# A change to a kernel

A Trainium2 kernel in raw Bass. Each change is traced through the code before it is run; then its result is given, and at the end why.

## The inputs

From the reference program:

~~~python
D_MODEL = 1024
BATCH = 1
SEQ = 512
DEPTH = 2
GRID_W = 64
CTX_LEN = 256
N_MIXERS = 2
HEAD_DIM = 64
N_Q_HEADS = D_MODEL // HEAD_DIM
N_KV_HEADS = N_Q_HEADS // 4
GQA_GROUP = N_Q_HEADS // N_KV_HEADS
Q_DIM = N_Q_HEADS * HEAD_DIM
KV_DIM = N_KV_HEADS * HEAD_DIM
WINDOW = 128
ATTN_BLOCK = 128
ROPE_THETA = 10000.0
ROPE_AXIS_DIM = HEAD_DIM // 2
CONV_WIDTH = 3
D_FF_DENSE = 2816
N_EXPERTS = 8
TOP_K = 2
D_FF_EXPERT = 3584
MOE_BLOCK = 128
LN_EPS = 1e-5
MASK_VALUE = -1e30
DEEPNORM_ALPHA = (2 * DEPTH) ** 0.25
DEEPNORM_BETA = (8 * DEPTH) ** -0.25
N_ATTN_LAYERS = (DEPTH + N_MIXERS - 1) // N_MIXERS
N_CONV_LAYERS = DEPTH // N_MIXERS
N_DENSE_LAYERS = (DEPTH + 1) // 2
N_MOE_LAYERS = DEPTH // 2
kernel_name = 'hybrid_window_gqa_shortconv_moe_dit'
_drawn_inputs = setup_inputs
def setup_inputs(seed: int = 0) -> dict:
    key = jax.random.key(seed)
    ks = jax.random.split(key, 22)
    D = D_MODEL
    def nrm(k, shape, scale):
        return jax.random.normal(k, shape, jnp.float32) * scale
    return {
        'x': nrm(ks[0], (BATCH, SEQ, D), 1.0),
        'c': nrm(ks[1], (BATCH, D), 1.0),
        'ctx': nrm(ks[2], (BATCH, CTX_LEN, D), 1.0),
        'c_ctx': nrm(ks[3], (D,), 1.0),
        'w_mod': nrm(ks[4], (DEPTH, D, 6 * D), 0.5 * D ** -0.5),
        'b_mod': nrm(ks[5], (DEPTH, 6 * D), 0.01),
        'ln_g': 1.0 + nrm(ks[6], (DEPTH, 2, D), 0.02),
        'ln_b': nrm(ks[7], (DEPTH, 2, D), 0.02),
        'attn_w_qkv': nrm(ks[8], (N_ATTN_LAYERS, D, Q_DIM + 2 * KV_DIM), D ** -0.5),
        'attn_w_o': nrm(ks[9], (N_ATTN_LAYERS, Q_DIM, D), Q_DIM ** -0.5 * DEEPNORM_BETA),
        'attn_sink': nrm(ks[10], (N_ATTN_LAYERS, N_Q_HEADS), 0.5),
        'conv_w_in': nrm(ks[11], (N_CONV_LAYERS, D, 3 * D), D ** -0.5),
        'conv_w': nrm(ks[12], (N_CONV_LAYERS, CONV_WIDTH, D), CONV_WIDTH ** -0.5),
        'conv_w_out': nrm(ks[13], (N_CONV_LAYERS, D, D), D ** -0.5 * DEEPNORM_BETA),
        'ffn_w1': nrm(ks[14], (N_DENSE_LAYERS, D, D_FF_DENSE), D ** -0.5),
        'ffn_w3': nrm(ks[15], (N_DENSE_LAYERS, D, D_FF_DENSE), D ** -0.5),
        'ffn_w2': nrm(ks[16], (N_DENSE_LAYERS, D_FF_DENSE, D), D_FF_DENSE ** -0.5 * DEEPNORM_BETA),
        'moe_router': nrm(ks[17], (N_MOE_LAYERS, D, N_EXPERTS), D ** -0.5),
        'moe_w1': nrm(ks[18], (N_MOE_LAYERS, N_EXPERTS, D, D_FF_EXPERT), D ** -0.5),
        'moe_w3': nrm(ks[19], (N_MOE_LAYERS, N_EXPERTS, D, D_FF_EXPERT), D ** -0.5),
        'moe_w2': nrm(ks[20], (N_MOE_LAYERS, N_EXPERTS, D_FF_EXPERT, D), D_FF_EXPERT ** -0.5 * DEEPNORM_BETA),
    }
def setup_inputs(seed=0):
    import zlib
    import numpy as np
    out = dict(_drawn_inputs(seed))
    spreads = {}
    factors = {'ctx': 6.689, 'c_ctx': 3.238, 'b_mod': 6.411, 'attn_sink': 64.0}
    for name, (base, spread) in spreads.items():
        noise = np.random.default_rng([zlib.crc32(name.encode()), seed]).standard_normal(out[name].shape)
        drawn = base * np.exp(spread * noise) if base else spread * noise
        out[name] = __import__('jax').numpy.asarray(drawn.astype(out[name].dtype))
    for name, factor in factors.items():
        out[name] = (out[name] * factor).astype(out[name].dtype)
    return out
~~~

## The kernel

This version passes the check below. Parts that the changes do not touch are left out, as marked.

~~~python
from contextlib import ExitStack, contextmanager
import concourse.bass as bass
from concourse import mybir
F32 = mybir.dt.float32
F32R = mybir.dt.float32r
I32 = mybir.dt.int32
U32 = mybir.dt.uint32
ALU = mybir.AluOpType
ACT = mybir.ActivationFunctionType
AX = mybir.AxisListType
P = 128
D = 1024
KD = D // P
T = 512
CTX = 256
HD = 64
NH = 16
NKV = 4
FF = 2816
NE = 8
FE = 3584
UNIT = 2048
BLK = 128
NBLK = T // BLK
WIN = 3 * BLK
NKEY = CTX + WIN
FF_PARTS = (8, 6, 8)
GROUPS = FE // 512
# ... lines 29 to 34 stand in the diff
SCALE = HD ** -0.5
MASKED = -1e30
DOWN6 = ([0, 1], [2, 3, 4], [5, 6, 7])
NPAIR = NBLK * NH // 2
# ... lines 39 to 50 left out
MOD_A = 8
MOD_E = 12
MOD_B = 4
N_MODB = 7
MOD_AT = {"dn0": 0, "up1": 1, "dn1": 2, "up2": 3, "up2b": 4, "co": 5}
SM = {}
# ... lines 57 to 59 left out
    SM[_n] = (_o, _o + _w)
# ... lines 61 to 63 left out
N_RC = 272
class Turns:
    def __init__(self):
        self.at, self.levels = {}, []
    def n(self, key):
        v = self.at.get(key, 0) + 1
        self.at[key] = v
        for i, per in self.levels:
            if per.get(key):
                v = i * per[key] + v
        return v
    def skip(self, key, k):
        self.at[key] = self.at.get(key, 0) + k
# ... lines 77 to 80 left out
    def loop(self, eng, count, per, start=0):
        before = dict(self.at)
# ... lines 83 to 91 left out
def program(nc, small, xT_in, ctxT_in, rope, maskin, rconst, lnrow, w_mod, w_pre, w_moe, out):
    with ExitStack() as ctx:
        def sem(name):
            return ctx.enter_context(nc.semaphore(name))
        base = 16512
        limit = 229344
        cur = [base]
        def put(name, shape, dt, at=None):
            size = 4
            for s in shape[1:]:
                size *= s
            off = cur[0] if at is None else at
            t = nc.alloc_sbuf_tensor_at(name, shape, dt, offset=off)
            if at is None:
                cur[0] += size
                assert cur[0] <= limit, (name, cur[0])
# ... lines 108 to 114 stand in the diff
        LO = [put(f"lo{i}", [P, UNIT], F32R) for i in range(3)]
        o_xz = cur[0]
        XZ = put("xz", [P, KD, T], F32)
        o_ah = cur[0]
# ... lines 119 to 125 stand in the diff
        SILC = put("silc", [P, KD, 2], F32)
        IDR = put("idr", [P, P], F32R)
        NRM = put("nrm", [P, NH], F32)
        NM = put("nm", [P, NH], F32)
# ... lines 130 to 134 left out
        cur[0] = (cur[0] + 63) // 64 * 64
        r2 = cur[0]
# ... lines 137 to 174 left out
        XTH = put("xth", [P, KD, CAP], F32R, o_xz)
        XTL = put("xtl", [P, KD, CAP], F32R, o_xz + 8192)
        XR = put("xr", [P, 4, D], F32, r2)
        RAW += [put(f"raw{i}", [P, UNIT], F32, r2 + 16384 + 8192 * (i - 4)) for i in (4, 5)]
        XG = put("xg", [P, 2, D], F32, r2 + 32768)
        HH = put("hh", [P, 2, CAP], F32R, r2 + 40960)
        HL = put("hl", [P, 2, CAP], F32R, r2 + 43008)
        SE = put("se", [P, 2, CAP], F32, r2 + 45056)
        HE = put("he", [P, 2, CAP], F32, r2 + 47104)
# ... lines 184 to 189 left out
        RT = put("rt", [P, N_RC], F32, r2 + 45088)
# ... lines 191 to 207 left out
        OH = put("oh", [P, 2, 4, NE], F32, o + 1504)
        MM = put("mm", [P, 4, NE], F32, o + 1760)
        DD = put("dd", [P, 4, 4], F32, o + 1888)
        PB = put("pb", [P, 4, NE], F32, o + 1952)
        PT1 = put("pt1", [P, 4, NE], F32, o + 2080)
        DF = put("df", [P, 2, 4], F32, o + 2208)
# ... lines 214 to 219 stand in the diff
        GA = put("ga", [P, 2, 4], F32, o + 32)
        RI = put("ri", [P, 16], I32, o + 64)
        assert o + 128 <= limit
        LNR = put("lnr", [P, 2, D], F32, base)
        G2R = put("g2r", [P, D], F32, base + 8192)
        DG = put("dg", [P, KD, P], F32, base + 12288)
        YG = [[put(f"yg{i}{c}", [P, D], F32, base + 16384 + 8192 * i + 4096 * c) for c in range(2)] for i in range(4)]
        ZF = [put(f"zf{i}", [P, D], F32, base + 49152 + 4096 * i) for i in range(4)]
        JUNK = [put(f"junk{i}", [P, D], F32, base + 65536 + 8704 * i) for i in range(2)]
        DGA = put("dga", [P, 8, P], F32, base + 69632)
        ST = put("st", [P, 2, 4], F32, base + 73728)
        STV = put("stv", [P, 4], F32, base + 73760)
        STR = put("str", [P, 4], F32, base + 73792)
# ... lines 233 to 239 stand in the diff
        raw_used = [sem(f"raw_used{i}") for i in range(6)]
        hi_ready = [sem(f"hi_ready{i}") for i in range(6)]
        unit_done = [sem(f"unit_done{i}") for i in range(3)]
        pair_free = [sem(f"pair_free{i}") for i in range(3)]
# ... lines 244 to 261 left out
            "first_half_done", "part_done", "rstd_ready", "shift_ready", "norm_rows", "u_ready", "xn_ready", "t_ready"))
        sg_ready, f_ready, fh_ready, fl_ready = map(sem, ("silu_ready", "f_ready", "fh_ready", "fl_ready"))
        cs_ready, yc_ready = sem("cs_ready"), sem("yc_ready")
        mask_ready, pos_full, gate_in, gate_exp = map(sem, ("choice_ready", "pos_full", "gate_in", "gate_exp"))
# ... lines 266 to 272 stand in the diff
        se_ready, he_ready, hh_ready, hl_ready = map(sem, ("se_ready", "he_ready", "hh_ready", "hl_ready"))
        up_done = [sem("up_first_done"), sem("up_second_done")]
        y_full, ys_a, ys_b, ys_free, y_out = map(sem, ("y_full", "ys_a", "ys_b", "ys_free", "y_out"))
# ... lines 276 to 284 left out
        ident = sm("ident")
        mean_w = sm("mean")
        bmod = sm("bmod").rearrange("p (v t) -> p v t", v=2)
# ... lines 288 to 302 left out
        def ring_per(svs):
            per = {}
            for r in svs:
# ... lines 306 to 312 stand in the diff
                 5: LO5[:].rearrange("p (k n) -> p k n", k=KD)}
        RAW_TURN = {("raw", r): 1 for r in range(6)}
        XT_ORDER = (0, 1, 3, 2)
# ... lines 316 to 354 left out
        def attention_act(act, first_done):
            act.preload_act_table(ACT.Exp)
            for s in range(1, NPAIR + 4):
                p = s - 2
                if 0 <= p < NPAIR:
# ... lines 360 to 362 left out
                    act.activation(PTS[p % 2][:, 0:4, :], turned(0, 4), ACT.Copy).then_inc(pta_ready, 1)
# ... lines 364 to 376 left out
                if q % 2 and q >= 3 and (q - 3) // 2 < NPAIR // 2:
# ... lines 378 to 380 left out
                    act.activation(RROW[t % 2][:], rows_view(), ACT.Copy).then_inc(rrow_ready, 1)
                if s % 2 and s >= 5:
                    t = (s - 5) // 2
                    act.wait_ge(nt_ready, t + 1)
                    act.activation(AH[batch_at(t)], NT[t % 2][:], ACT.Copy).then_inc(oh_ready, 1)
        def attention_dve(dve, tn, late):
# ... lines 387 to 389 left out
            for s in range(NPAIR + 4):
# ... lines 391 to 397 left out
                if s % 2 == 0 and s >= 4 and s // 2 - 2 < NPAIR // 2:
# ... lines 399 to 402 left out
                    dve.tensor_tensor(NT[t % 2][:], out2, RROW[t % 2][:], ALU.mult).then_inc(nt_ready, 1)
# ... lines 404 to 427 left out
        def attention_pe(pe, second_done):
# ... lines 429 to 431 left out
            def scores(s):
# ... lines 433 to 435 left out
                first, last = win[0] * BLK, (win[-1] + 1) * BLK
                def part(f, c, n, keys):
                    rows_ = slice(HD * f, HD * f + HD)
# ... lines 439 to 466 left out
            def row_sums(t):
                pe.wait_ge(rs_ready, t + 1)
                for q in range(2):
                    for f in range(2):
                        h = batch_cols(t).start + 2 * q + f
                        ins = pe.matmul(PSF[HD * f:HD * f + HD, ROWS_AT + q * BLK:ROWS_AT + (q + 1) * BLK],
                                        RS[:, h:h + 1].to_broadcast([P, HD]), ident, start=True, stop=True,
                                        skip_group_check=True, tile_position=(0, HD * f))
# ... lines 475 to 482 left out
            def values(p, chunks):
                b, kp, n = p // 8, p % 8 // 4, n_keys(p)
                for c in chunks:
                    for f in range(2):
# ... lines 487 to 489 left out
                        ins = pe.matmul(PS[HD * f:HD * f + HD, 7, (p % 2) * BLK:(p % 2 + 1) * BLK], v,
                                        PTS[p % 2][:, n * f + c, :], start=(c == 0), stop=(c == n - 1),
                                        skip_group_check=True, tile_position=(0, HD * f))
# ... lines 493 to 531 left out
        def _(sp):
            t = Turns()
            sp.dma_start(SMALL[:], small).then_inc(small_in, 16)
            def load(slot, src):
                sp.wait_ge(raw_used[slot], t.n(("raw", slot)))
                sp.dma_start(RAW[slot][:], src).then_inc(raw_loaded[slot], 16)
# ... lines 538 to 540 left out
            sp.dma_start(CX[:], ctxT_in).then_inc(cxin, 16)
            sp.dma_start(XZ[:], xT_in).then_inc(xin, 16)
            sp.dma_start(MASKF[:], maskin[:, 1, :]).then_inc(mask_in, 16)
            load(1, w_pre[1])
            sp.dma_start(COS[:], rope[:, 0:T]).then_inc(rope_in, 16)
            sp.dma_start(SIN[:], rope[:, T:2 * T]).then_inc(rope_in, 16)
# ... lines 547 to 552 left out
            for name, count, svs in PLAN[2:]:
# ... lines 554 to 559 left out
                else:
                    for j, r in enumerate(svs):
                        load(r, w_pre[u0 + j])
                u0 += count * units
            t.skip(("raw", 3), 1)
            def unit(i):
                return w_moe[bass.ds(i, 1), :, :].rearrange("o p n -> (o p) n") if not isinstance(i, int) else w_moe[i]
# ... lines 567 to 585 stand in the diff
            n_over = sp.value_load(RI[0:1, 11:12], min_val=0, max_val=MAX_OVER)
            with sp.If(n_over > 0):
                with t.loop(sp, n_over, times(RAW_TURN, GROUPS)) as x:
                    e = sp.value_load(RI[0:1, bass.ds(x + 8, 1)], min_val=0, max_val=NE - 1)
                    first_units(e * (6 * GROUPS), (0, 1, 2, 3, 4))
                    with t.loop(sp, GROUPS - 1, RAW_TURN) as g:
                        next_units(e * (6 * GROUPS) + g * 6)
                    load(WHERE[5][0], unit(e * (6 * GROUPS) + (6 * GROUPS - 1)))
            sp.wait_ge(raw_used[WHERE[5][0]], n_over * GROUPS + last_used)
            sp.dma_start(LNR[:], lnrow.rearrange("p (a n) -> p a n", a=2)).then_inc(lnr_in, 16)
            outv = out[0].rearrange("(t p) d -> t p d", p=P)
            for i in range(4):
                sp.wait_ge(out_ready, i + 1)
                sp.dma_start(outv[i], ZF[i][:]).then_inc(out_done, 16)
            sp.wait_ge(out_done, 64)
        @block.gpsimd
        def _(pool):
# ... lines 603 to 605 left out
            with pool.Fori(0, N_ROWS // P) as a:
                pool.dma_start(xg_d[bass.ds(a * P, P), :].rearrange("p (b n) -> p b n", b=2), zeros).then_inc(zeroed, 16)
            with pool.Fori(NE * CAP // P, N_ROWS // P) as a:
                pool.dma_start(yg_d[bass.ds(a * P, P), :].rearrange("p (b n) -> p b n", b=2), zeros).then_inc(zeroed, 16)
            pool.wait_ge(zeroed, ALL_ZEROED)
            pool.wait_ge(ol_ready, 4 * NBLK)
            pool.dma_start(RT[:], rconst).then_inc(rc_in, 16)
# ... lines 613 to 618 left out
            pool.wait_ge(raw_used[3], 1 + 2 + MOD_E // 2)
# ... lines 620 to 622 left out
            for u in range(n_units):
                n, slot = u // MOD_B, u % (2 * MOD_B)
# ... lines 625 to 628 left out
                pool.tensor_tensor(w, w, silc, ALU.mult).then_inc(pool_step, 1)
# ... lines 630 to 634 left out
                pool.tensor_tensor(MSB[:, slot:slot + 1, :], w[:, 0:1, :], w[:, 1:2, :], ALU.add).then_inc(pool_step, 1)
# ... lines 636 to 638 left out
                pool.sem_inc(mod_sums, 1)
            pool.sem_inc(raw_used[3], 1)
            pool.wait_ge(dest_ready, 1)
            for i in range(4):
                pool.wait_ge(ht_ready, i + 1)
                for c in range(2):
                    pool.indirect_dma_start(xg_d[:, :], bass.IndirectOffsetOnAxis(ap=DI[:, c, i:i + 1], axis=0),
                                            HT[:, i, :], None).then_inc(scattered, 16)
            pool.wait_ge(scattered, 16 * 8)
# ... lines 648 to 659 stand in the diff
            with pool.Fori(0, NE - 1) as e:
# ... lines 661 to 678 stand in the diff
            t = Turns()
            def full_split(r, h):
                act.wait_ge(raw_loaded[r], t.n(("raw", r)) * 16)
                act.wait_ge(unit_done[h], t.n(("hs", h)))
                act.activation(HI[h][:], RAW[r][:], ACT.Copy).then_inc(hi_ready[h], 1)
            def done(h):
                act.wait_ge(unit_done[h], t.n(("ud", h)) + 1)
            for s in raw_used:
                act.sem_inc(s, 1)
# ... lines 688 to 693 stand in the diff
            act.sem_inc(ys_a, 1)
            act.wait_ge(small_in, 16)
            act.activation(SILC[:].rearrange("p k v -> p (k v)"), sm("cc"), ACT.Silu)
            act.wait_ge(silp_zero, 1)
            act.activation(SILP[:, :, 0:2], sm("cc").rearrange("p (k v) -> p k v", v=2), ACT.Silu).then_inc(silc_ready, 1)
            act.activation(IDR[:], ident, ACT.Copy).then_inc(idr_ready, 1)
            def mod_row(p):
                act.wait_ge(raw_used[2 * (p % 2) + 1], 2 + p // 2)
                act.activation(MP[p][:], PS[:, p, :], ACT.Copy).then_inc(mrow_ready, 1)
# ... lines 703 to 707 left out
            def mod_part(e):
                act.wait_ge(raw_used[3], 4 + e)
                act.wait_ge(mod_full, 1)
                act.activation(MP[e][:], PS[:, 6, :], ACT.Copy).then_inc(mrow_ready, 1)
# ... lines 712 to 725 left out
            for k in range(KD):
                act.activation(XZ[:, k, :], XZ[:, k, :], ACT.Copy, scale=ALPHA).then_inc(alpha_done, 1)
# ... lines 728 to 730 left out
            act.activation(MASK[:], MASKF[:], ACT.Copy).then_inc(idr_ready, 1)
# ... lines 732 to 737 left out
            def modulated(stage, h, k):
# ... lines 739 to 745 left out
                act.activation(AH[:, k, at], TMP[k % 2][:, at], ACT.Copy).then_inc(ah_ready, 1)
# ... lines 747 to 766 left out
            def high(j):
                r, h = WHERE[j]
                act.wait_ge(raw_loaded[r], t.n(("raw", r)) * 16)
                act.activation(HI_OF[j], raw8(r), ACT.Copy).then_inc(hi_ready[h], 1)
            def gated_tile(b, n, at):
                act.activation(SG[b][:], PS[:, 2 * b, :], ACT.Silu).then_inc(sg_ready, 1)
                act.wait_ge(f_ready, n)
                act.activation(FH[:, at, :].rearrange("p o n -> p (o n)"), TMP[b][:], ACT.Copy).then_inc(fh_ready, 1)
            fl = {"n": 0, "part": 0}
            for name, count, svs in PLAN:
# ... lines 777 to 802 left out
                if name == "conv":
                    def gate_tiles():
                        act.activation(CS[:], PS[:, 0:2, :], ACT.Copy).then_inc(cs_ready, 1)
                    def conv_tiles(i, at):
                        act.wait_ge(yc_ready, i + 1)
                        act.activation(FH[:, at, :], TM2[:], ACT.Copy).then_inc(fh_ready, 1)
# ... lines 809 to 839 left out
                for j, h in enumerate(svs):
# ... lines 841 to 856 left out
                    if name == "kv" and j == 0:
                        act.activation(KC[:].rearrange("p a n -> p (a n)"), PS[:, 2, :], ACT.Copy).then_inc(kv_ready, 1)
                        mod_part(0)
                    if name == "kv" and j == 1:
                        act.activation(VC[:].rearrange("p a n -> p (a n)"), PS[:, 3, :], ACT.Copy).then_inc(kv_ready, 1)
                        act.wait_ge(kv_ready, 2)
                        act.sem_inc(pair_free[1], 1)
                        act.activation(V[:].rearrange("p (b a) n -> p b (a n)", b=2), PS[:, 4:6, :],
                                       ACT.Copy).then_inc(kv_ready, 1)
                        act.wait_ge(kv_ready, 3)
                        act.sem_inc(pair_free[2], 1)
# ... lines 868 to 882 left out
            act.wait_ge(routed, 1)
            act.wait_ge(unit_done[2], t.n(("hs", 2)))
            act.preload_act_table(ACT.Silu)
            def silu(q):
                act.wait_ge(up_done[q], t.n(("up", q)))
# ... lines 888 to 898 stand in the diff
                act.wait_ge(ys_free, r)
                act.activation(YS[:, 0, :].rearrange("p (b n) -> p b n", b=2), PS[:, 4:6, :], ACT.Copy).then_inc(ys_a, 1)
            def group(upto=None):
                silu(0)
                high(0)
                hidden(0)
# ... lines 905 to 917 left out
            def last_group(r):
# ... lines 919 to 922 left out
                hidden(1)
                result(r)
            turn = dict(RAW_TURN)
            turn.update({("up", 0): 1, ("up", 1): 1, "ht": 2})
            turn_e = times(turn, GROUPS)
# ... lines 928 to 933 stand in the diff
                with t.loop(act, GROUPS - 1, turn):
                    group()
                group(e + 1)
            with t.loop(act, GROUPS - 1, turn):
# ... lines 938 to 956 left out
            act.activation(G2R[:].rearrange("p (b n) -> p b n", b=2), PS[:, 0:2, :], ACT.Copy).then_inc(g2_ready, 1)
            for i in range(4):
                act.wait_ge(zf_ready, i + 1)
                act.activation(JUNK[0][:], ZF[i][:], ACT.Copy, scale=1.0 / D, accum_out=ST[:, 0, i:i + 1]).then_inc(st_ready, 1)
                act.activation(JUNK[1][:], ZF[i][:], ACT.Square, scale=D ** -0.5, accum_out=ST[:, 1, i:i + 1]).then_inc(st_ready, 1)
# ... lines 962 to 964 left out
        def _(dve):
            t = Turns()
            def step(ins):
                ins.then_inc(dve_step, 1)
                dve.wait_ge(dve_step, t.n("step"))
            def split(r, h):
                dve.wait_ge(hi_ready[h], t.n(("hs", h)))
                dve.tensor_tensor(LO[h][:], RAW[r][:], HI[h][:].bitcast(F32), ALU.subtract).then_inc(raw_used[r], 1)
# ... lines 973 to 975 left out
            def mod_batch(n):
                first = MOD_A + MOD_E + n * MOD_B
# ... lines 978 to 981 left out
                dve.scalar_tensor_tensor(out=MOD[:, 0, cols_], in0=PS[:, 7, 0:2 * MOD_B], scalar=float(D),
                                         in1=bmod[:, 0, cols_], op0=ALU.mult, op1=ALU.add).then_inc(mod_free, 1)
# ... lines 984 to 990 left out
            dve.tensor_tensor(SEL[:], SEL[:], ident[:, 96:98], ALU.add).then_inc(sel_ready, 1)
            split(0, 0)
            dve.wait_ge(mod_full, t.n("mod"))
            dve.tensor_tensor(MOD[:, :, 0:2 * MOD_A], PS[:, 7, 0:4 * MOD_A].rearrange("p (t v) -> p v t", v=2),
                              bmod[:, :, 0:2 * MOD_A], ALU.add).then_inc(mod_free, 1)
# ... lines 996 to 1001 left out
            for k in range(KD + 1):
                if k < KD:
                    if k >= 2:
                        dve.wait_ge(cxl_ready, k - 1)
                    dve.tensor_scalar(TMP[k % 2][:, 0:CTX], CX[:, k, :], CG[:, k:k + 1], MOD[:, 1, k:k + 1],
                                      ALU.mult, ALU.add).then_inc(ctx_tmp, 1)
                if k >= 1:
                    dve.wait_ge(ctx_tmp, k)
                    dve.wait_ge(cxh_ready, k)
                    dve.tensor_tensor(CXL[:, k - 1, :], TMP[(k - 1) % 2][:, 0:CTX], CXH[:, k - 1, :].bitcast(F32),
                                      ALU.subtract).then_inc(cxl_ready, 1)
            nt = [0]
            def modulate(stage, shift, n_of):
                for k in range(KD):
# ... lines 1016 to 1019 left out
                    dve.tensor_scalar(TMP[k % 2][:], XZ[:, k, :], COEF[:, stage, 0, k:k + 1], shift[:, k:k + 1],
                                      ALU.mult, ALU.add).then_inc(tmp_ready, 1)
# ... lines 1022 to 1178 left out
            for name, count, svs in PLAN:
# ... lines 1180 to 1245 left out
                elif name == "conv":
# ... lines 1247 to 1250 left out
                    def conv_round(i, at, cols_, first):
# ... lines 1252 to 1279 left out
                        dve.tensor_tensor(FL[:, at, :], TM2[:], FH[:, at, :].bitcast(F32),
                                          ALU.subtract).then_inc(fl_ready, 1)
# ... lines 1282 to 1284 left out
                else:
# ... lines 1286 to 1295 left out
                    tiles = DOWN6 if name == "dn1" else [[2 * j, 2 * j + 1] for j in range(4)]
# ... lines 1297 to 1299 left out
                    for j, h in enumerate(svs):
# ... lines 1301 to 1316 left out
                        for k in tiles[j]:
# ... lines 1318 to 1321 left out
                            if lastpart:
# ... lines 1323 to 1325 left out
                                if k % 2:
                                    dve.sem_inc(pair_free[bank // 2], 1)
# ... lines 1328 to 1331 left out
                            else:
                                step(ins)
                                if k % 2:
                                    dve.sem_inc(pair_free[bank // 2], 1)
# ... lines 1336 to 1341 left out
            def by_expert(a):
                return a.rearrange("p (o e) -> p o e", o=1).to_broadcast([P, NBLK, NE])
# ... lines 1344 to 1360 left out
            dve.tensor_tensor(MM[:], OH[:, 0], OH[:, 1], ALU.add).then_inc(mask_ready, 1)
            dve.tensor_tensor(DD[:, 0, :], MX[:, :, 1], MX[:, :, 0], ALU.subtract).then_inc(gate_in, 1)
            def affine_tile(dst, i, first, second):
                src = XR[:, i, :].rearrange("p (b n) -> p b n", b=2)
# ... lines 1365 to 1372 left out
            dve.wait_ge(pos_full, 1)
            step(dve.tensor_copy(RF[:, 0:8], PS[:, 2, 32:40]))
            step(dve.tensor_scalar(OV[:, 0, :], RF[:, 0:8], float(CAP), None, ALU.is_gt))
# ... lines 1376 to 1390 stand in the diff
            step(dve.tensor_copy(RF[:, 11:12], OV[:, 1, 7:8]))
# ... lines 1392 to 1399 stand in the diff
            step(dve.tensor_tensor(GA[:, 1, :], DD[:, 1, :], GA[:, 0, :], ALU.mult))
            dve.wait_ge(spread_full, 4)
            dve.wait_ge(ht_ready, 4)
# ... lines 1403 to 1405 left out
            def gated(q):
                dve.wait_ge(se_ready, t.n("se"))
                dve.tensor_tensor(HE[:], SE[:], up_view(q, 1), ALU.mult).then_inc(he_ready, 1)
            def hidden(q):
                dve.wait_ge(hh_ready, t.n("hh"))
                dve.tensor_tensor(HL[:].rearrange("p a n -> p (a n)"), PS[:, 2 * q, :],
                                  HH[:].rearrange("p a n -> p (a n)").bitcast(F32), ALU.subtract).then_inc(hl_ready, 1)
            def token_tiles(i):
                q = XT_ORDER[i]
                dve.wait_ge(xth_ready, t.n("xth"))
                dve.tensor_tensor(XTL[:, 2 * q:2 * q + 2, :].rearrange("p k n -> p (k n)"), PS[:, q, :],
                                  XTH[:, 2 * q:2 * q + 2, :].rearrange("p k n -> p (k n)").bitcast(F32),
                                  ALU.subtract).then_inc(xtl_ready, 1)
            def result(r):
                dve.wait_ge(y_full, r)
                dve.wait_ge(ys_free, r)
                dve.tensor_copy(YS[:, 1, :].rearrange("p (b n) -> p b n", b=2), PS[:, 6:8, :]).then_inc(ys_b, 1)
# ... lines 1423 to 1451 left out
            dve.sem_inc(ys_b, 1)
# ... lines 1453 to 1515 left out
        def _(pe):
# ... lines 1517 to 1559 left out
            def mod_unit(r, outs):
                pe.wait_ge(raw_loaded[r], t.n(("raw", r)) * 16)
                for k in range(KD):
                    j = 32 * (k % 4)
                    ins = pe.matmul(outs[j:j + 32, :], SILP[:, k, :], raw8(r)[:, k, :], start=(k < 4), stop=(k >= 4),
                                    skip_group_check=True, tile_position=(0, j))
# ... lines 1566 to 1587 left out
            def mod_cols(e):
# ... lines 1589 to 1591 left out
                for c in range(4):
                    at = 4 * e + c
                    ins = pe.matmul(PS[:, 7, at:at + 1], MP[e][:, c * P:(c + 1) * P], SEL[:, 0:1], start=True, stop=True,
                                    skip_group_check=True)
# ... lines 1596 to 1795 left out
            def rows(i):
# ... lines 1797 to 1800 left out
                if i == 2:
                    pe.wait_ge(dest_ready, 1)
# ... lines 1803 to 1806 left out
            def spread(bank, which):
                for k in range(KD):
                    ins = pe.matmul(PS[:, bank + k // 4, (k % 4) * P:(k % 4 + 1) * P],
                                    COEF[:, 3, which, k:k + 1].to_broadcast([P, P]), ident, start=True, stop=True,
                                    skip_group_check=True)
# ... lines 1812 to 1823 left out
            for j in range(4):
                ins = pe.matmul(PS[:, 2, 32:40], ones, MM[:, j, :], start=(j == 0), stop=(j == 3),
                                skip_group_check=True)
# ... lines 1827 to 1833 left out
            pe.wait_ge(routed, 1)
            def arrived(j):
                r, _ = WHERE[j]
                pe.wait_ge(raw_used[r], t.n(("raw", r)) + 1)
            def token_tiles(i):
                q = XT_ORDER[i]
                for k in (2 * q, 2 * q + 1):
                    for s in range(2):
# ... lines 1842 to 1848 stand in the diff
                ks = [k for i in XT_ORDER for k in (2 * i, 2 * i + 1)] if r is not None else list(range(KD))
                for s in range(tiles):
                    cols_ = slice(s * P, (s + 1) * P)
# ... lines 1852 to 1872 stand in the diff
                    for s in range(tiles):
                        cols_ = slice(s * P, (s + 1) * P)
                        for b in range(2):
                            ins = three(PS[:, 4 + 2 * s + b, :], HH[:, k, cols_], HL[:, k, cols_],
                                        hi[:, k, b * 512:(b + 1) * 512], lo[:, k, b * 512:(b + 1) * 512],
                                        first and k == 0, True)
# ... lines 1879 to 1919 stand in the diff
                    pe.wait_ge(xg_in, x * 16 + 16 * (NE + 1))
                    for i in range(4):
                        token_tiles(i)
                    expert(2, x + (NE + 1), False)
            pe.wait_ge(dg_ready, 1)
            for k in range(KD):
                ins = pe.matmul(PS[:, k // 4, (k % 4) * P:(k % 4 + 1) * P], mean_w, DG[:, k, :], start=True, stop=True,
                                skip_group_check=True)
            ins.then_inc(g2_full, 1)
            pe.wait_ge(dga_ready, 1)
            for i in range(4):
# ... lines 1931 to 1933 left out
                for b in range(2):
                    for c in range(2):
                        ins = pe.matmul(PS[:, (2 * i + 2) % 8 + b, :], DGA[:, 2 * i + c, :],
                                        YG[i][c][:, 512 * b:512 * b + 512], start=(c == 0), stop=(c == 1),
                                        skip_group_check=True)
                ins.then_inc(y_mixed, 1)
def kernel(**inputs):
# ... lines 1941 to 1958 left out
    up = np.stack([w1, w3], axis=2).reshape(FF // P, P, UNIT)
# ... lines 1960 to 1970 left out
    for name, count, units in SEGMENTS:
# ... lines 1972 to 1983 left out
    def put(name, v):
        lo, hi = SM[name]
        small[:, lo:hi] = v.reshape(P, hi - lo)
# ... lines 1987 to 2026 left out
~~~

## The check

Each version is built for the chip and then run in the instruction-level simulator with its race detector on. The run must end, and the outputs must be finite and agree with the reference within bounds. A version can fail by a data race, a semaphore race, a deadlock, NaN or inf, wrong values, a read of memory that it has not written, or a refusal by the build. The simulator fills memory that was never written with NaN and refuses most reads of bytes that still belong to an earlier tile.

## Change 1, to the kernel above

~~~diff
--- before.py
+++ after.py
@@ -29,6 +29,10 @@
 CAP = 256
 MAX_OVER = 2 * T // (CAP + 1)
 N_ROWS = (NE + MAX_OVER) * CAP
+PIECE = 32
+PIECE_MAX = 64
+PIECE_ROWS = N_ROWS
+N_PIECED = NE - 1
 ALL_ZEROED = 16 * (N_ROWS + MAX_OVER * CAP) // P
 ALPHA = 4 ** 0.25
 EPS = 1e-5
@@ -108,7 +112,8 @@
             else:
                 assert at + size <= limit, (name, at + size)
             return t
-        RAW = [put(f"raw{i}", [P, UNIT], F32) for i in range(4)]
+        RAWU = [put(f"raw_pair{q}", [P, 2, KD, 256], F32) for q in range(2)]
+        RAW = [RAWU[i // 2][:, i % 2].rearrange("p k n -> p (k n)") for i in range(4)]
         o_hi = cur[0]
         HI = [put(f"hi{i}", [P, UNIT], F32R) for i in range(3)]
         o_lo = cur[0]
@@ -119,7 +124,10 @@
         AH = put("ah", [P, KD, T], F32R)
         o_al = cur[0]
         AL = put("al", [P, KD, T], F32R)
+        o_small = cur[0]
         SMALL = put("small", [P, N_SM], F32)
+        HF = put("hf", [P, 2, PIECE_MAX], F32, o_small + 4 * SM["bmod"][0])
+        assert 2 * PIECE_MAX <= SM["bmod"][1] - SM["bmod"][0]
         MOD = put("mod", [P, 2, 2 * 48], F32)
         COEF = put("coef", [P, 4, 4, KD], F32)
         CG = put("cg", [P, KD], F32)
@@ -214,6 +222,16 @@
         RF = put("rf", [P, 16], F32, o + 2240)
         OV = put("ov", [P, 3, NE], F32, o + 2304)
         ADJ = put("adj", [P, NE], F32, o + 2400)
+        XTF = put("xtf", [P, KD, PIECE_MAX], F32, r2 + 65536)
+        OP = put("op", [P, 2, 4, NE], F32, r2 + 65536)
+        TTF = put("ttf", [P, NE, GROUPS], F32, r2 + 65792)
+        BACK = put("back", [P, 2, 4], U32, o + 2592)
+        PIECE_ADD = put("piece_add", [P, NE], F32, o + 2624)
+        PIECED = put("pieced", [P, NE], F32, o + 2656)
+        INP = put("inp", [P, 4, NE], F32, o + 2688)
+        TT = put("tt", [P, NE * GROUPS], I32, o + 2816)
+        BEFORE = put("before", [P, NE], F32, o + 3040)
+        assert o + 3072 <= r2 + 68608
         YS = put("ys", [P, 2, D], F32, r2 + 68608)
         o = r2 + 68000 // 32 * 32
         DI = put("di", [P, 2, 4], U32, o)
@@ -233,7 +251,7 @@
         SQM = put("sqm", [P, 4], F32, base + 73856)
         PS = ctx.enter_context(nc.psum_tensor("ps", [P, 8, 512], F32))
         xg_d = nc.dram_tensor("dispatched_x", [N_ROWS, D], F32).ap()
-        yg_d = nc.dram_tensor("expert_y", [N_ROWS, D], F32).ap()
+        yg_d = nc.dram_tensor("expert_y", [N_ROWS + N_PIECED * PIECE_MAX, D], F32).ap()
         small_in, xin, cxin, rope_in, mask_in, rc_in, lnr_in = map(sem, (
             "small_in", "x_in", "ctx_in", "rope_in", "mask_in", "routing_const_in", "lnrow_in"))
         raw_loaded = [sem(f"raw_loaded{i}") for i in range(6)]
@@ -266,7 +284,8 @@
         wra_ready, wsum_ready, spread_full, ht_ready, xr_ready = map(sem, (
             "router_scaled", "router_sums", "affine_rows_full", "ht_ready", "xr_ready"))
         tr_full, tr_free = sem("rows_full"), sem("rows_free")
-        dest_ready, routed = sem("dest_ready"), sem("routed")
+        dest_ready, routed, back_ready = sem("dest_ready"), sem("routed"), sem("gather_rows_ready")
+        piece_read = [sem(f"piece_read_{n}") for n in ("up_first", "up_second", "down_first", "down_second")]
         zero_ready, zeroed, scattered = sem("zero_ready"), sem("zeroed"), sem("scattered")
         ht_full = sem("ht_full")
         xg_in, xt_full, xth_ready, xtl_ready = map(sem, ("xg_in", "xt_full", "xth_ready", "xtl_ready"))
@@ -306,7 +325,8 @@
                 for key in ("raw", "hs", "ud"):
                     per[(key, r)] = per.get((key, r), 0) + 1
             return per
-        WHERE = {0: (0, 0), 1: (1, 1), 5: (2, 5), 2: (3, 3), 3: (4, 4), 4: (5, 2)}
+        WHERE = {0: (0, 0), 1: (1, 1), 2: (2, 3), 3: (3, 4), 4: (5, 2), 5: (4, 5)}
+        READER = {0: 0, 1: 0, 2: 1, 3: 1, 4: 2, 5: 3}
         HI_OF = {0: HIA[:, 0], 1: HIA[:, 1], 2: HIB[:, 0], 3: HIB[:, 1], 4: HI[2][:].rearrange("p (k n) -> p k n", k=KD),
                  5: HI5[:].rearrange("p (k n) -> p k n", k=KD)}
         LO_OF = {0: LOA[:, 0], 1: LOA[:, 1], 2: LOB[:, 0], 3: LOB[:, 1], 4: LO[2][:].rearrange("p (k n) -> p k n", k=KD),
@@ -567,19 +587,27 @@
             def first_units(at, units):
                 for j in units:
                     load(WHERE[j][0], unit(at + j))
-            def next_units(at):
+            def next_units(at, read=None):
+                def after_piece(j, src):
+                    slot = WHERE[j][0]
+                    sp.wait_ge(raw_used[slot], t.n(("raw", slot)))
+                    if read is not None:
+                        sp.wait_ge(piece_read[READER[j]], read[0] if j == 5 else read[1])
+                    sp.dma_start(RAW[slot][:], src).then_inc(raw_loaded[slot], 16)
                 for j in (0, 1):
-                    load(WHERE[j][0], unit(at + (6 + j)))
-                load(WHERE[5][0], unit(at + 5))
+                    after_piece(j, unit(at + (6 + j)))
+                after_piece(5, unit(at + 5))
                 for j in (2, 3, 4):
-                    load(WHERE[j][0], unit(at + (6 + j)))
-            first_units(0, (0, 1, 2))
+                    after_piece(j, unit(at + (6 + j)))
+            first_units(0, (0, 1, 2, 3))
             sp.wait_ge(stats_full, 5)
-            first_units(0, (3, 4))
+            first_units(0, (4,))
             sp.wait_ge(routed, 1)
             sp.wait_ge(xg_in, 16)
             with t.loop(sp, NE * GROUPS - 1, RAW_TURN) as g:
-                next_units(g * 6)
+                now = sp.value_load(TT[0:1, bass.ds(g, 1)], min_val=1, max_val=NE * GROUPS + 1)
+                then = sp.value_load(TT[0:1, bass.ds(g + 1, 1)], min_val=1, max_val=NE * GROUPS + 1)
+                next_units(g * 6, (now, then))
             load(WHERE[5][0], unit((NE * GROUPS - 1) * 6 + 5))
             last_used = t.n(("raw", WHERE[5][0]))
             t.skip(("raw", WHERE[5][0]), -1)
@@ -648,12 +676,18 @@
             def rows(buf, i):
                 at = slice(i * CAP, (i + 1) * CAP) if isinstance(i, int) else bass.ds(i * CAP, CAP)
                 return buf[at, :].rearrange("(s p) n -> p s n", p=P)
-            def store(i, n):
+            def store(i, n, pieces):
                 pool.wait_ge(ys_a, n + 1)
                 pool.wait_ge(ys_b, n + 1)
                 pool.sem_inc(pool_turn, 1)
                 pool.dma_start(rows(yg_d, i), YS[:]).then_inc(y_out, 16)
-                pool.wait_ge(y_out, n * 16)
+                if pieces:
+                    to = yg_d[bass.ds(i * PIECE_MAX + PIECE_ROWS, PIECE_MAX), :].rearrange("(u t) n -> t u n", t=PIECE)
+                    for c in range(4):
+                        pool.dma_start(to[:, :, c * 256:(c + 1) * 256],
+                                       YS[c * PIECE:(c + 1) * PIECE, 1, 0:512].rearrange("p (u n) -> p u n", u=2)
+                                       ).then_inc(y_out, 16)
+                pool.wait_ge(y_out, n * 80 if pieces else (n + 4 * N_PIECED) * 16)
                 pool.sem_inc(ys_free, 1)
             pool.wait_ge(routed, 1)
             pool.dma_start(XG[:], rows(xg_d, 0)).then_inc(xg_in, 16)
@@ -661,18 +695,19 @@
                 pool.wait_ge(xt_full, e * 4 + 4)
                 pool.sem_inc(pool_turn, 1)
                 pool.dma_start(XG[:], rows(xg_d, e + 1)).then_inc(xg_in, 16)
-                store(e, e + 1)
+                store(e, e + 1, True)
             n_over = pool.value_load(RI[0:1, 11:12], min_val=0, max_val=MAX_OVER)
-            store(NE - 1, NE)
+            store(NE - 1, NE, False)
             with pool.If(n_over > 0):
                 with pool.Fori(0, n_over) as x:
                     pool.dma_start(XG[:], rows(xg_d, x + NE)).then_inc(xg_in, 16)
-                    store(x + NE, x + (NE + 1))
+                    store(x + NE, x + (NE + 1), False)
             pool.sem_inc(y_done, 1)
+            pool.wait_ge(back_ready, 1)
             for i in range(4):
                 for c in range(2):
                     pool.indirect_dma_start(YG[i][c][:, :], None, yg_d[:, :],
-                                            bass.IndirectOffsetOnAxis(ap=DI[:, c, i:i + 1], axis=0)
+                                            bass.IndirectOffsetOnAxis(ap=BACK[:, c, i:i + 1], axis=0)
                                             ).then_inc(yg_in[i], 16)
         @block.scalar
         def _(act):
@@ -688,6 +723,8 @@
             for s in unit_done:
                 act.sem_inc(s, 1)
             for s in pair_free:
+                act.sem_inc(s, 1)
+            for s in piece_read:
                 act.sem_inc(s, 1)
             act.sem_inc(mod_free, 1)
             act.sem_inc(ys_free, 1)
@@ -888,11 +925,15 @@
                 act.activation(SE[:], up_view(q, 0), ACT.Silu).then_inc(se_ready, 1)
             def hidden(q):
                 act.wait_ge(ht_full, t.n("ht"))
-                act.activation(HH[:].rearrange("p a n -> p (a n)"), PS[:, 2 * q, :], ACT.Copy).then_inc(hh_ready, 1)
+                act.activation(HH[:].rearrange("p a n -> p (a n)"), PS[:, 2 * q, :], ACT.Copy)
+                act.activation(HF[:], PS[:, 2 * q, :].rearrange("p (k n) -> p k n", k=2)[:, :, P:P + PIECE_MAX],
+                               ACT.Copy).then_inc(hh_ready, 1)
             def token_tiles(i):
                 q = XT_ORDER[i]
                 act.wait_ge(xt_full, t.n("xt"))
-                act.activation(XTH[:, 2 * q:2 * q + 2, :].rearrange("p k n -> p (k n)"), PS[:, q, :],
+                act.activation(XTH[:, 2 * q:2 * q + 2, :].rearrange("p k n -> p (k n)"), PS[:, q, :], ACT.Copy)
+                act.activation(XTF[:, 2 * q:2 * q + 2, :],
+                               PS[:, q, :].rearrange("p (k n) -> p k n", k=2)[:, :, P:P + PIECE_MAX],
                                ACT.Copy).then_inc(xth_ready, 1)
             def result(r):
                 act.wait_ge(y_full, r)
@@ -928,6 +969,7 @@
             turn_e["xt"] = 4
             for j in (2, 3, 4):
                 high(j)
+            act.wait_ge(back_ready, 1)
             for i in range(4):
                 token_tiles(i)
             with t.loop(act, NE - 1, turn_e) as e:
@@ -1376,15 +1418,16 @@
             step(dve.tensor_tensor_scan(OV[:, 1, :], RT[:, 0:8], OV[:, 0, :], 0.0, ALU.mult, ALU.add))
             step(dve.tensor_scalar(ADJ[:], OV[:, 1, :], float(CAP), float((NE - 2) * CAP), ALU.mult, ALU.add))
             dve.tensor_scalar(PT1[:].rearrange("p t e -> p (t e)"), PS[:, 2, 0:32], float(CAP), None, ALU.is_ge)
+            dve.tensor_scalar(INP[:].rearrange("p t e -> p (t e)"), PS[:, 2, 0:32], float(P), None, ALU.is_ge)
             step(dve.tensor_tensor(ADJ[:], ADJ[:], RT[:, 264:272], ALU.subtract))
             dve.tensor_tensor(PB[:], PS[:, 2, 0:4 * NE].rearrange("p (b e) -> p b e", b=NBLK), by_expert(RT[:, 264:272]),
                               ALU.add)
             step(dve.tensor_tensor(PT1[:], PT1[:], by_expert(ADJ[:]), ALU.mult))
             step(dve.tensor_tensor(PB[:], PB[:], PT1[:], ALU.add))
             for c in range(2):
-                ins = dve.tensor_tensor(OH[:, c], OH[:, c], PB[:], ALU.mult)
+                ins = dve.tensor_tensor(OP[:, c], OH[:, c], PB[:], ALU.mult)
             step(ins)
-            step(dve.tensor_reduce(DF[:], OH[:], AX.X, ALU.add))
+            step(dve.tensor_reduce(DF[:], OP[:], AX.X, ALU.add))
             dve.tensor_copy(DI[:], DF[:]).then_inc(dest_ready, 1)
             for i in range(1, 4):
                 row_tile(i)
@@ -1392,8 +1435,35 @@
             for x in range(MAX_OVER):
                 step(dve.tensor_scalar(OV[:, 2, :], OV[:, 1, :], float(x), None, ALU.is_le))
                 step(dve.tensor_reduce(RF[:, 8 + x:9 + x], OV[:, 2, :], AX.X, ALU.add))
-            step(dve.tensor_copy(RI[:, 0:12], RF[:, 0:12]))
+            counts = RF[:, 0:8]
+            iota = RT[:, 256:264]
+            dve.tensor_scalar(PIECED[:], counts, float(P), None, ALU.is_gt)
+            dve.tensor_scalar(BEFORE[:], counts, float(P + PIECE), None, ALU.is_gt)
+            step(dve.tensor_scalar(PIECE_ADD[:], iota, float(PIECE_MAX - CAP), float(PIECE_ROWS - P), ALU.mult, ALU.add))
+            step(dve.tensor_tensor(BEFORE[:], BEFORE[:], PIECED[:], ALU.add))
+            step(dve.scalar_tensor_tensor(out=PIECED[:], in0=counts, scalar=float(P + PIECE_MAX), in1=PIECED[:],
+                                          op0=ALU.is_le, op1=ALU.mult))
+            step(dve.scalar_tensor_tensor(out=PIECED[:], in0=iota, scalar=float(N_PIECED), in1=PIECED[:],
+                                          op0=ALU.is_lt, op1=ALU.mult))
+            step(dve.scalar_tensor_tensor(out=counts, in0=counts, scalar=float(P + PIECE_MAX), in1=BEFORE[:],
+                                          op0=ALU.is_gt, op1=ALU.add))
+            dve.tensor_copy(RI[:, 0:12], RF[:, 0:12])
+            step(dve.tensor_tensor_scan(BEFORE[:], RT[:, 0:8], PIECED[:], 0.0, ALU.mult, ALU.add))
+            dve.tensor_tensor(TTF[:], PIECED[:].rearrange("p (e o) -> p e o", o=1).to_broadcast([P, NE, GROUPS]),
+                              iota[:, 0:GROUPS].rearrange("p (o g) -> p o g", o=1).to_broadcast([P, NE, GROUPS]), ALU.mult)
+            step(dve.tensor_tensor(BEFORE[:], BEFORE[:], PIECED[:], ALU.subtract))
+            step(dve.tensor_scalar(BEFORE[:], BEFORE[:], float(GROUPS), 1.0, ALU.mult, ALU.add))
+            step(dve.tensor_tensor(TT[:].rearrange("p (e g) -> p e g", e=NE), TTF[:],
+                                   BEFORE[:].rearrange("p (e o) -> p e o", o=1).to_broadcast([P, NE, GROUPS]), ALU.add))
             dve.sem_inc(routed, 1)
+            step(dve.tensor_tensor(PIECE_ADD[:], PIECE_ADD[:], PIECED[:], ALU.mult))
+            step(dve.tensor_tensor(INP[:], INP[:], by_expert(PIECE_ADD[:]), ALU.mult))
+            step(dve.tensor_tensor(PB[:], PB[:], INP[:], ALU.add))
+            for c in range(2):
+                ins = dve.tensor_tensor(OP[:, c], OH[:, c], PB[:], ALU.mult)
+            step(ins)
+            step(dve.tensor_reduce(DF[:], OP[:], AX.X, ALU.add))
+            dve.tensor_copy(BACK[:], DF[:]).then_inc(back_ready, 1)
             dve.wait_ge(gate_exp, 1)
             step(dve.tensor_scalar(DD[:, 2, :], DD[:, 1, :], 1.0, None, ALU.add))
             step(dve.reciprocal(GA[:, 0, :], DD[:, 2, :]))
@@ -1842,7 +1912,17 @@
                         ins = pe.transpose(PS[:, q, (k % 2) * CAP + s * P:(k % 2) * CAP + (s + 1) * P],
                                            XG[:, s, k * P:(k + 1) * P], ident)
                 ins.then_inc(xt_full, 1)
-            def up(q, tiles, r=None, hidden=None):
+            def piece_up(q, pieces):
+                outs = PS[:, 2 * q + 1, :].rearrange("p (a n) -> p a n", a=2)
+                for u in range(pieces):
+                    for k in range(KD):
+                        for j in range(4):
+                            ins = pe.matmul(outs[PIECE * j:PIECE * (j + 1), :, 64 * u:64 * u + 64],
+                                            XTF[:, k, PIECE * u:PIECE * (u + 1)], RAWU[q][:, :, k, 64 * j:64 * j + 64],
+                                            start=(k == 0), stop=(k == KD - 1), skip_group_check=True,
+                                            tile_position=(0, PIECE * j))
+                ins.then_inc(piece_read[q], 1)
+            def up(q, tiles, r=None, hidden=None, pieces=0):
                 for j in (2 * q, 2 * q + 1):
                     arrived(j)
                 hi, lo = ((HIA, LOA), (HIB, LOB))[q]
@@ -1852,21 +1932,42 @@
                     for i, k in enumerate(ks):
                         if r is not None and s == 0 and i % 2 == 0:
                             pe.wait_ge(xtl_ready, r * 4 - (3 - i // 2))
+                        if pieces and i == (0 if r is None else KD - 1):
+                            piece_up(q, pieces)
                         ins = three(PS[:, 2 * q + s, :], XTH[:, k, cols_], XTL[:, k, cols_],
                                     hi[:, :, k, :], lo[:, :, k, :], i == 0, i == KD - 1)
                         if hidden is not None and (s, i) == (0, 2):
-                            turn_hidden(hidden, tiles)
+                            turn_hidden(hidden, tiles, pieces)
                 ins.then_inc(up_done[q], 1)
-            def turn_hidden(q, tiles):
+            def turn_hidden(q, tiles, pieces=0):
                 pe.wait_ge(he_ready, t.n("he"))
                 for k in range(2):
                     for s in range(tiles):
                         ins = pe.transpose(PS[:, 2 * q, k * CAP + s * P:k * CAP + (s + 1) * P],
                                            HE[:, s, k * P:(k + 1) * P], ident)
+                for u in range(pieces):
+                    for h in range(2):
+                        rows_ = slice(64 * h, 64 * h + 64)
+                        ins = pe.matmul(PS[rows_, 2 * q, :].rearrange("p (k n) -> p k n", k=2)[:, :, P + PIECE * u:P + PIECE * (u + 1)],
+                                        HE[:, 1, 64 * u:64 * u + 64],
+                                        ident.rearrange("p (k h n) -> p k h n", k=2, h=2)[:, :, h, :], start=True, stop=True,
+                                        skip_group_check=True, tile_position=(0, 64 * h))
                 ins.then_inc(ht_full, 1)
-            def down(q, tiles, first=False):
+            def piece_down(q, pieces, first):
+                w = RAW[WHERE[4 + q][0]][:].rearrange("p (k n) -> p k n", k=2)
+                for u in range(pieces):
+                    for k in range(2):
+                        for c in range(4):
+                            ins = pe.matmul(PS[PIECE * c:PIECE * (c + 1), 6, 256 * u:256 * u + 256],
+                                            HF[:, k, PIECE * u:PIECE * (u + 1)], w[:, k, 256 * c:256 * c + 256],
+                                            start=(first and k == 0), stop=True, skip_group_check=True,
+                                            tile_position=(0, PIECE * c))
+                ins.then_inc(piece_read[2 + q], 1)
+            def down(q, tiles, first=False, pieces=0):
                 arrived(4 + q)
                 pe.wait_ge(hl_ready, t.n("hl"))
+                if pieces:
+                    piece_down(q, pieces, first)
                 hi = (HI[2], HI5)[q][:].rearrange("p (k n) -> p k n", k=2)
                 lo = (LO[2], LO5)[q][:].rearrange("p (k n) -> p k n", k=2)
                 for k in range(2):
@@ -1879,41 +1980,55 @@
                 return ins
             turn = {("raw", r): 1 for r in range(6)}
             turn.update({"he": 2, "hl": 2})
-            def expert(tiles, r, more):
-                up(0, tiles, r)
-                up(1, tiles, hidden=0)
+            def expert(tiles, r, more, pieces=0):
+                up(0, tiles, r, pieces=pieces)
+                up(1, tiles, hidden=0, pieces=pieces)
                 pe.wait_ge(ys_a, r)
                 pe.wait_ge(ys_b, r)
-                down(0, tiles, True)
-                turn_hidden(1, tiles)
+                down(0, tiles, True, pieces)
+                turn_hidden(1, tiles, pieces)
                 with t.loop(pe, GROUPS - 1, turn):
-                    up(0, tiles)
-                    down(1, tiles)
-                    turn_hidden(0, tiles)
-                    up(1, tiles)
-                    down(0, tiles)
-                    turn_hidden(1, tiles)
+                    up(0, tiles, pieces=pieces)
+                    down(1, tiles, pieces=pieces)
+                    turn_hidden(0, tiles, pieces)
+                    up(1, tiles, pieces=pieces)
+                    down(0, tiles, pieces=pieces)
+                    turn_hidden(1, tiles, pieces)
                 if more:
                     pe.wait_ge(xg_in, r * 16 + 16)
                     for i in range(3):
                         token_tiles(i)
-                down(1, tiles).then_inc(y_full, 1)
+                down(1, tiles, pieces=pieces).then_inc(y_full, 1)
                 if more:
                     token_tiles(3)
-            def either(e, r, more):
-                count = pe.value_load(RI[0:1, bass.ds(e, 1)], min_val=0, max_val=T)
+            def kind_of(e):
+                return pe.value_load(RI[0:1, bass.ds(e, 1)], min_val=0, max_val=3)
+            def pieced(e, r):
+                kind = kind_of(e)
                 saved = dict(t.at)
-                with pe.If(count < P + 1):
-                    expert(1, r, more)
+                with pe.If(kind < 1):
+                    expert(1, r, True)
+                for n in (1, 2):
+                    t.at = dict(saved)
+                    with pe.If(kind == n):
+                        expert(1, r, True, n)
+                t.at = dict(saved)
+                with pe.If(kind > 2):
+                    expert(2, r, True)
+            def whole(e, r):
+                kind = kind_of(e)
+                saved = dict(t.at)
+                with pe.If(kind < 1):
+                    expert(1, r, False)
                 t.at = saved
-                with pe.If(count > P):
-                    expert(2, r, more)
+                with pe.If(kind > 0):
+                    expert(2, r, False)
             pe.wait_ge(xg_in, 16)
             for i in range(4):
                 token_tiles(i)
             with t.loop(pe, NE - 1, times(turn, GROUPS)) as e:
-                either(e, e + 1, True)
-            either(NE - 1, NE, False)
+                pieced(e, e + 1)
+            whole(NE - 1, NE)
             n_over = pe.value_load(RI[0:1, 11:12], min_val=0, max_val=MAX_OVER)
             with pe.If(n_over > 0):
                 with t.loop(pe, n_over, times(turn, GROUPS)) as x:
~~~

### Trace

1. Hunks in order.
- Constants `PIECE` to `N_PIECED`.
- `RAW[0..3]` become views of two `RAWU` pairs.
- `HF` laid over `bmod` in `SMALL`.
- New SBUF: `XTF`, `OP`, `TTF` at fixed r2 offsets; `BACK`, `PIECE_ADD`, `PIECED`, `INP`, `TT`, `BEFORE` at `o+2592` to `o+3072`.
- `yg_d` grows by 7*64 rows.
- Semaphores `back_ready`, `piece_read[4]`.
- `WHERE` permuted, `READER` added.
- SP: `next_units` waits on `piece_read` through `TT`.
- Pool: four extra stores for each of experts 0 to 6, final gather by `BACK`.
- ACT: `piece_read` seeds, second copies to `HF` and `XTF`, a `back_ready` wait.
- DVE: `OP` replaces `OH` as product, kinds, `TT`, `BACK`.
- PE: `piece_up` (banks 1, 3), hidden matmuls (banks 0, 2), `piece_down` (bank 6), new branches.

2. SP counts. `TT[7e+g]` = 1 + 7*(pieced experts before e) + g if e is pieced. With expert 0 alone pieced: TT = 1,2,...,7,8,8,... At g=0, j=0 waits `piece_read[0] >= TT[1] = 2`: the seed plus group 0's `piece_up(0)`. j=5 waits `piece_read[3] >= TT[0] = 1`, the seed, since no earlier group used that slot. Middle, g=6: j=0 waits 8 = 1+7. Last trip g=54 reads TT[54] and TT[55], inside 56 entries. Counts agree.

3. Can these waits deadlock? Inside an expert's loop PE order is up(0,G), down(1,G-1), up(1,G), down(0,G); at an expert's first group down(1,G-1) comes before up(0,G). SP loads j=0,1 of G+1 after up(0,G), then j=5 of G after down(1,G-1), then j=2,3,4. No awaited reader needs a later load. It closes. `piece_up` reads RAW after `arrived`, so the split has finished and the data has landed.

4. Pool counts. Seven experts post 5*16 = 80 each: `n*80`. For expert 7, 7*80+16 = 576, and (8+28)*16 = 576. Overflow adds 16 a turn. The four destinations take columns 256c and rows 32u+t; the source partitions 32c, columns 256u match `piece_down`. `BACK`: e*256+pos + e*(64-256)+N_ROWS-128 = N_ROWS+64e+pos-128. Correct.

5. Hidden layout. `piece_up` puts hidden 64j+m of token t at partition 32j+t. The identity view selects columns 64k+32h+n, so j=2k+h, and output row 64h+m of k holds hidden 128k+64h+m. Correct. `HF` is rewritten only after `ht_full`, which follows the `piece_down` that read it. `HF` is read after `hl_ready`, which follows `hh_ready`. Both close.

6. `piece_up` bank reuse: bank 2q+1 was last read by `silu`/`gated`, and PE waited `he_ready`. In the r case `piece_up(0)` comes at i=7, after the wait at i=6 for `xtl_ready >= 4r`, so the whole `XTF` is written and banks 0 to 3 are read. For u=1, `start=(k==0)` clears bits after u=0 is complete; nothing is added there later. Harmless.

7. `piece_down` differs: accumulation goes on across 14 calls. With `first` and pieces=2: u=0,k=0 has start and writes bank 6 columns 0:256 of quadrant c; u=0,k=1 adds; u=1,k=0 has `start=(first and k == 0)` = True in the same bank and quadrant. The Trainium skill's PSUM page states that a starting matmul clears the bits of the whole 2 KiB bank over the quadrants written. Columns 0:256 then hold data with clear bits. The next `down(1)` u=0,k=0 has start False and overwrites: the first 256 of 3584 hidden units are lost for 32 tokens. This bites only when an expert 0 to 6 has 161 to 192 tokens. The inputs do not show the counts, so this is conditional.

8. Placement of `XTF`: `r2 + 65536`, 8*64*4 = 2048 bytes, ending at r2+67584. What lies there? The line setting `o` is left out, but the new assert gives `o + 3072 <= r2 + 68608`, so o <= r2+65536. `DI`/`GA`/`RI` occupy r2+68000 to r2+68128. With o = r2+65536 that is o+2464 to o+2592, inside the gap between `ADJ` (ends o+2432) and `BACK` (starts o+2592), and o+3072 meets `YS` exactly. The packing points strongly to o = r2+65536.

9. Under that base `XTF` covers o to o+2048, and there, of the printed tensors, `OP` and `TTF`, `OH` (o+1504 to 1760), `MM` (to 1888), `DD` (o+1888 to 1952) and `PB` (to 2080). Which are still live? ACT waits `back_ready` before its first `token_tiles`. `OP`, `OH` and `PB` are last read by the ops producing `DF`, before `BACK` posts. `TTF` is read before `routed`. `MM` was read by PE for `pos_full`. These close.

10. `DD` is not closed by that wait. After `dve.tensor_copy(BACK[:], DF[:]).then_inc(back_ready, 1)`, DVE runs `dve.wait_ge(gate_exp, 1)`, writes `DD[:, 2, :]` from `DD[:, 1, :]`, takes its reciprocal and multiplies `DD[:, 1, :]` into `GA[:, 1, :]`. All these follow the increment ACT waits for.

11. ACT's side: `XT_ORDER = (0, 1, 3, 2)`, so i=2 has q=3 and writes `XTF[:, 6:8, :]`. k=7 covers bytes o+1792 to o+2048, which contains `DD`. ACT's waits up to there are `back_ready` 1 and `xt_full`. `xt_full` comes from PE transposes behind `routed` and `xg_in`; `xg_in` comes from Pool behind `routed`. `routed` is posted earlier still. Does ACT wait for anything DVE posts after the `GA` lines? The printed `token_tiles` has no such wait, and `gate_exp` is a signal DVE waits for. Nothing orders the accesses in the printed lines. Several ACT copies usually let DVE win, but engines have independent streams, and timing is no dependency. This holds for every routing.

12. Remaining places: `HF` needs 128 floats against 192 of `bmod`. `RT` shares bytes with `SE`, but its last read precedes `routed`. BACK, TT and PIECE_ADD lie above `XTF`. PE quadrants at 0/32/64/96 and M=64 at 0/64 match their output starts.

13. Ranking: the `DD`/`XTF` overlap comes before the first expert and holds for any counts, resting on the inferred base of `o`. The bank 6 clearing comes later and needs a two-piece expert, giving finite wrong values. The forecast is a data race between DVE's gate arithmetic on `DD` and ACT's write of `XTF` k=7, with wrong values second.

Verdict before the run: it fails with a data race (chance of passing: 17 in 100).

### Result

The version passed the check.

## Why change 1 passed

A near version read memory that it had not written, or went out of bounds:

~~~text
RuntimeError: Attempt to read data for sbuf tensor raw_up0_53 (id: 10) accessed memory that's potentially conflicting with
  - raw0_49 (line 108, 
~~~

From that version to this one:

~~~diff
--- before.py
+++ after.py
@@ -113,6 +113,6 @@
                 assert at + size <= limit, (name, at + size)
             return t
-        RAW = [put(f"raw{i}", [P, UNIT], F32) for i in range(4)]
-        RAWU = [put(f"raw_up{q}", [P, 2, KD, 256], F32, base + 2 * q * UNIT * 4) for q in range(2)]
+        RAWU = [put(f"raw_pair{q}", [P, 2, KD, 256], F32) for q in range(2)]
+        RAW = [RAWU[i // 2][:, i % 2].rearrange("p k n -> p (k n)") for i in range(4)]
         o_hi = cur[0]
         HI = [put(f"hi{i}", [P, UNIT], F32R) for i in range(3)]
@@ -252,5 +252,5 @@
         PS = ctx.enter_context(nc.psum_tensor("ps", [P, 8, 512], F32))
         xg_d = nc.dram_tensor("dispatched_x", [N_ROWS, D], F32).ap()
-        yg_d = nc.dram_tensor("expert_y", [N_ROWS + NE * PIECE_MAX, D], F32).ap()
+        yg_d = nc.dram_tensor("expert_y", [N_ROWS + N_PIECED * PIECE_MAX, D], F32).ap()
         small_in, xin, cxin, rope_in, mask_in, rc_in, lnr_in = map(sem, (
             "small_in", "x_in", "ctx_in", "rope_in", "mask_in", "routing_const_in", "lnrow_in"))
@@ -589,15 +589,15 @@
                     load(WHERE[j][0], unit(at + j))
             def next_units(at, read=None):
-                def after_piece(j):
+                def after_piece(j, src):
+                    slot = WHERE[j][0]
+                    sp.wait_ge(raw_used[slot], t.n(("raw", slot)))
                     if read is not None:
                         sp.wait_ge(piece_read[READER[j]], read[0] if j == 5 else read[1])
+                    sp.dma_start(RAW[slot][:], src).then_inc(raw_loaded[slot], 16)
                 for j in (0, 1):
-                    after_piece(j)
-                    load(WHERE[j][0], unit(at + (6 + j)))
-                after_piece(5)
-                load(WHERE[5][0], unit(at + 5))
+                    after_piece(j, unit(at + (6 + j)))
+                after_piece(5, unit(at + 5))
                 for j in (2, 3, 4):
-                    after_piece(j)
-                    load(WHERE[j][0], unit(at + (6 + j)))
+                    after_piece(j, unit(at + (6 + j)))
             first_units(0, (0, 1, 2, 3))
             sp.wait_ge(stats_full, 5)
~~~

The change could most easily break in `piece_up`, which reads the raw up-projection weights with strides across two slots. `RAWU = [put(f"raw_pair{q}", [P, 2, KD, 256], F32) for q in range(2)]` allocates each pair once. `RAW = [RAWU[i // 2][:, i % 2]...]` makes each of slots 0 to 3 a view of its pair. The DMA into `RAW[slot][:]` and the matmul read of `RAWU[q][:, :, k, ...]` therefore touch one tensor. `pe.wait_ge(raw_used[r], ...)` in `arrived` puts the read after the landed load, and `piece_read` holds back the next load.

The near version allocated `raw0` to `raw3` and laid `raw_up{q}` over the same bytes. The message names `raw_up0_53` as read and `raw0_49` as conflicting. The deciding rule comes from the message and the checker's stated behaviour: for most reads, bytes written under one tensor may not be read through another. The diff's other edits, the order of the two SP waits and the size of `yg_d`, do not touch that pair.

The `SP` counts from `TT`, the `80`-per-store count and the hidden layout also agree by recount. The pass does not show that every routing is right.

On a chip. No chip run of this version is shown, and a pass in the simulator leaves that open.

The trace in hindsight. No step examined `RAWU` against `RAW`; step 1 only listed it. The printed allocation closes that risk.

Steps 8 to 11 led to the wrong forecast. Step 8 inferred `o = r2 + 65536` from packing, since the line setting `o` is left out. Step 11's "Nothing orders the accesses" and step 13's forecast then depended on that base. The assert gives only an upper bound. The printed lines show no wait by ACT for DVE's work on `DD` after `back_ready`. Either the base differs, or a left-out line orders the pair; the pass does not say which. The forecast should have been weaker.

Step 7's second fault stands in the passing version: with `pieces=2`, `start=(first and k == 0)` at u=1 clears the bits of u=0's columns, by the Trainium skill's PSUM page. The next `piece_down` call, for the second half of the same group, then overwrites them. Likely no expert among the first seven had 161 to 192 tokens in the check; the counts are not printed, so this is not shown.

To carry over. When a kernel needs a second shape over bytes that a DMA fills, check that both names are views of one allocation, because this checker refuses most reads through a separately allocated overlay. Do not build a race forecast on an offset inferred from packing.
